# A change to a kernel

A Trainium2 kernel in raw Bass. Each change is traced through the code before it is run; then its result is given, and at the end why.

## The inputs

From the reference program:

~~~python
D_MODEL = 2048
BATCH = 1
SEQ = 256
DEPTH = 1
N_Q_HEADS = 16
N_KV_HEADS = 4
HEAD_DIM = 64
WINDOW = 128
ATTN_BLOCK = 128
N_BUCKETS = 32
MAX_DISTANCE = 128
GLA_HEADS = 4
GLA_DK = D_MODEL // 2 // GLA_HEADS
GLA_DV = D_MODEL // GLA_HEADS
GLA_LOWRANK = 16
GLA_NORMALIZER = 16.0
GLA_CHUNK = 64
D_FF = 5632
CONV_WIDTH = 3
EPS = 1e-6
NEG_INF = -1e30
ATTN_Q_W = N_Q_HEADS * HEAD_DIM
ATTN_KV_W = N_KV_HEADS * HEAD_DIM
GLA_K_W = GLA_HEADS * GLA_DK
GLA_V_W = GLA_HEADS * GLA_DV
IN_SPLITS = (ATTN_Q_W, ATTN_KV_W, ATTN_KV_W, GLA_K_W, GLA_K_W, GLA_V_W, GLA_V_W, GLA_LOWRANK, D_MODEL, D_MODEL)
D_IN = sum(IN_SPLITS)
kernel_name = "hybrid_swa_sink_gla_convffn_adaln"
_drawn_inputs = setup_inputs
def setup_inputs(seed: int = 0) -> dict:
    key = jax.random.key(seed)
    ks = jax.random.split(key, 24)
    f32 = jnp.float32
    L, D = DEPTH, D_MODEL
    def nrm(k, shape, scale):
        return jax.random.normal(k, shape, f32) * scale
    return {
        "x": nrm(ks[0], (BATCH, SEQ, D), 1.0),
        "c": nrm(ks[1], (BATCH, D), 1.0),
        "rel_bias_table": nrm(ks[2], (N_BUCKETS, N_Q_HEADS), 0.5),
        "w_ada": nrm(ks[3], (L, D, 6 * D), D ** -0.5),
        "b_ada": nrm(ks[4], (L, 6 * D), 0.02),
        "norm1_gain": 1.0 + nrm(ks[5], (L, D), 0.02),
        "w_in": nrm(ks[6], (L, D, D_IN), D ** -0.5),
        "q_norm_gain": 1.0 + nrm(ks[7], (L, HEAD_DIM), 0.02),
        "k_norm_gain": 1.0 + nrm(ks[8], (L, HEAD_DIM), 0.02),
        "attn_sinks": nrm(ks[9], (L, N_Q_HEADS), 0.5),
        "w_gk_up": nrm(ks[10], (L, GLA_LOWRANK, GLA_K_W), GLA_LOWRANK ** -0.5),
        "b_gk": nrm(ks[11], (L, GLA_K_W), 0.02),
        "gla_norm_gain": 1.0 + nrm(ks[12], (L, GLA_DV), 0.02),
        "w_branch_attn": nrm(ks[13], (L, ATTN_Q_W, D), ATTN_Q_W ** -0.5),
        "w_branch_gla": nrm(ks[14], (L, GLA_V_W, D), GLA_V_W ** -0.5),
        "w_out": nrm(ks[15], (L, D, D), D ** -0.5),
        "norm2_gain": 1.0 + nrm(ks[16], (L, D), 0.02),
        "w_ffn_up": nrm(ks[17], (L, D, 2 * D_FF), D ** -0.5),
        "ffn_conv_w": nrm(ks[18], (L, CONV_WIDTH, 2 * D_FF), CONV_WIDTH ** -0.5),
        "ffn_conv_b": nrm(ks[19], (L, 2 * D_FF), 0.02),
        "w_ffn_down": nrm(ks[20], (L, D_FF, D), D_FF ** -0.5),
    }
def setup_inputs(seed=0):
    import zlib
    import numpy as np
    out = dict(_drawn_inputs(seed))
    spreads = {}
    factors = {'norm1_gain': 5.208,
     'q_norm_gain': 8.0,
     'k_norm_gain': 8.0,
     'attn_sinks': 200.0,
     'b_gk': 8.0,
     'gla_norm_gain': 8.0,
     'norm2_gain': 14.109,
     'ffn_conv_b': 16.573,
     'rel_bias_table': 5.2}
    for name, (base, spread) in spreads.items():
        noise = np.random.default_rng([zlib.crc32(name.encode()), seed]).standard_normal(out[name].shape)
        drawn = base * np.exp(spread * noise) if base else spread * noise
        out[name] = __import__('jax').numpy.asarray(drawn.astype(out[name].dtype))
    for name, factor in factors.items():
        out[name] = (out[name] * factor).astype(out[name].dtype)
    return out
~~~

## The kernel

This version passes the check below. Parts that the changes do not touch are left out, as marked.

~~~python
from contextlib import ExitStack
import numpy as np
import concourse.bass as bass
from concourse import mybir
F32 = mybir.dt.float32
F32R = mybir.dt.float32r
ALU = mybir.AluOpType
ACT = mybir.ActivationFunctionType
AX = mybir.AxisListType
ds = bass.ds
P = 128
D = 2048
T = 256
KT = D // P
NB = 512
NT = NB // P
HQ, HKV, DH = 16, 4, 64
NBUCKETS, MAXDIST = 32, 128
GH, DK, DV, LR, CH = 4, 256, 512, 16, 64
FF = 5632
FT = FF // P
D_IN = 11792
EPS = 1e-6
MASKED = -1e30
C_AQ, C_AKV, C_GQ, C_GV, C_GR, C_GLR = 0, 1024, 1536, 3584, 5632, 7680
C_GA, C_GB = 7696, 9744
SLOTS = 4
AHEAD = 4
ADA_SLOTS = 4
ADA_W = 1024
ADA_COLS = ADA_W // P
U_GA3 = 24
U_QKV = 32
U_GQK = 56
U_GV = 88
U_GR = 120
U_MERGE = 152
MERGE_UNITS = 8 + 4 + 8
U_WOUT = U_MERGE + 4 * MERGE_UNITS
U_UP = U_WOUT + 32
UP_STEPS = FF // NB
U_DOWN = U_UP + 16 * UP_STEPS
DOWN_UNITS = FT // 2
UNITS = U_DOWN + 4 * DOWN_UNITS
QK_STEPS = ((55, 56, 52), (56, 58, 54), (58, 60, 56))
EARLY = 8
PE_PARTS = ((1, 3), (5, 7), (5, 7), (5, 7), (5, 7), (7,), (7,), (7,))
DVE_PARTS = tuple(tuple(p for p in range(EARLY) if p not in mine) for mine in PE_PARTS)
COLS_BEFORE = tuple(2 * sum(len(p) for p in DVE_PARTS[:q]) for q in range(9))
E_GATE1, E_GATE2 = 4, 8
MOD_TILE = (None, None, 48, 56, 32, 40, 64, 72, 80, 88)
WOUT_EXTRA = ((1, 2, 1, 2), (1, 1, 1, 2), (1, 1, 1, 2), ())
GATE2_FIRST = 12
def one_hot_distances():
    dist = P - 1 - np.arange(P)
    half = NBUCKETS // 2
    large = half + (np.log(np.maximum(dist, 1) / half) / np.log(MAXDIST / half) * (NBUCKETS - half)).astype(np.int64)
    bucket = np.where(dist < half, dist, np.minimum(large, NBUCKETS - 1))
    return (np.arange(NBUCKETS)[:, None] == bucket[None, :]).astype(np.float32)
def merged_free(n):
    return 8 + n // 2 + n % 2
def gate2_tile(d):
    if GATE2_FIRST <= d < GATE2_FIRST + KT:
        return d - GATE2_FIRST
    if GATE2_FIRST + KT < d <= GATE2_FIRST + 2 * KT:
        return d - GATE2_FIRST - 1
def second_unit_of(n):
    return (n // 3, n % 3) if n < 18 else (6 + n % 2, (n - 18) // 2)
class Run:
    def __init__(self, base, i=None, per=0):
        self.base, self.i, self.per = base, i, per
    def at(self, k=0):
        return self.base + k if self.i is None else self.i * self.per + (self.base + k)
    def slot(self, k):
        return (self.base + k) % SLOTS
    def landed(self, k):
        n = 16 * ((self.base + k) // SLOTS + 1)
        return n if self.i is None else self.i * (16 * self.per // SLOTS) + n
class Own:
    def __init__(self, eng, sem):
        self.eng, self.sem, self.n, self.i, self.per = eng, sem, 0, None, 0
    def __call__(self, instruction):
        instruction.then_inc(self.sem, 1)
        self.n += 1
        self.eng.wait_ge(self.sem, self.n if self.i is None else self.i * self.per + self.n)
    def note(self, instruction):
        instruction.then_inc(self.sem, 1)
        self.n += 1
    def enter(self, i, per):
        self.i, self.per, self.start = i, per, self.n
    def leave(self, turns):
        assert self.n - self.start == self.per, (self.n - self.start, self.per)
        self.n, self.i = self.start + turns * self.per, None
def layer(nc, x, c, rel, w_ada, b_ada, g1, w_in, qg, kg, sinks, wgk, bgk, ggla, wba, wbg, wo, g2,
          w_up, conv_w, conv_b, w_dn, onehot, out):
    rel_dram = nc.dram_tensor("bias_by_distance", (HQ, P + 1, P), F32, kind="Internal").ap()
    ga_dram = nc.dram_tensor("ga_before_shift", (4, P, 2, NB), F32, kind="Internal").ap()
# ... lines 98 to 107 left out
    KB = 1024
    base = 16512
    def sb(name, at, shape, dt=F32):
        return nc.alloc_sbuf_tensor_at(name, shape, dt, offset=base + int(at * KB))
# ... lines 112 to 189 left out
    acc_dn = sb("acc_dn", 192, [P, ADA_W])
    ident = sb("ident", 204, [P, P])
    ones = sb("ones", 204.5, [P, P])
    vec = sb("vec", 205, [P, 5, P])
    def small(name, row, col, shape):
        return sb(name, 205 + (row * P + col) * 4 / KB, shape)
# ... lines 196 to 204 left out
    snkrow = sb("snkrow", 131.25, [1, HQ])
    halves = sb("halves", 130.5, [P, P])
    keep = sb("keep", 133, [P, T])
    at = sb("at", 115, [P, 384])
    psum = nc.alloc_psum_tensor("ps", [P, 8, NB], F32)
    ps = psum[:, 0:4].rearrange("p (b c) (j t) -> p b (c j) t", b=2, t=T)
    b4 = psum[:, 4]
    b56 = psum[:, 5:7].rearrange("p c (j t) -> p (c j) t", t=T)
    b7 = psum[:, 7]
    ps_tok = psum[:, 0:4].rearrange("p (b a) n -> p b a n", b=2)
    b56_tok = psum[:, 5:7]
    modp = b4[:, 0:ADA_COLS]
    rs_b = psum[:, 0, 0:T]
    hi_b4 = b4[:, T:2 * T]
    V_BADA = vec[:, 0, 0:96]
    V_G1 = vec[:, 0, 96:112]
    V_C = vec[:, 0, 112:128]
    V_G2 = vec[:, 1, 88:104]
    V_BGK = vec[:, 1, 104:112]
    V_GG = vec[:, 1, 112:116]
    V_QG = vec[:, 1, 116:117]
    V_KG = vec[:, 1, 117:118]
    with ExitStack() as ctx:
        def sem(name):
            return ctx.enter_context(nc.semaphore(name))
# ... lines 230 to 242 left out
        xsq_done, n1_root, n1_rstd, xs_done = sem("xsq_done"), sem("n1_root"), sem("n1_rstd"), sem("xs_done")
        x_tr, xnT_ready = sem("x_tr"), sem("xnT_ready")
        early_full = [sem(f"early_full{i}") for i in range(EARLY)]
        col_done, col_pe, col_sum, col_taken = sem("col_done"), sem("col_pe"), sem("col_sum"), sem("col_taken")
# ... lines 247 to 279 left out
        def rows(dram, n):
            return dram.rearrange("(r f) -> r f", f=n)
        @block.sync
        def _(sp):
            def load(u, k, src):
                if u.base + k >= SLOTS:
                    sp.wait_ge(lo_done, u.at(k - SLOTS + 1))
                sp.dma_start(stage[:, u.slot(k)], src).then_inc(stage_full[u.slot(k)], 16)
            def load_rows(a, k, src, kt, col, to=ada):
                if a.base + k >= ADA_SLOTS:
                    sp.wait_ge(ada_done, a.at(k - ADA_SLOTS + 1))
                col = slice(col, col + ADA_W)
                rows = src[:, kt, col] if isinstance(kt, int) else src[:, ds(kt, 1), col].rearrange("p k n -> p (k n)")
                sp.dma_start(to[:, a.slot(k)], rows).then_inc(ada_full[a.slot(k)], 16)
            def load_mod(e, k, to=ada):
                load_rows(Run(KT * e), k, ada_k, k, MOD_TILE[e] * P, to)
# ... lines 296 to 315 left out
            def save_ga(b):
                sp.wait_ge(ga_out, b + 1)
                sp.dma_start(ga_dram[b], ga_sb[:, b]).then_inc(ga_saved, 16)
            def store(b, t):
                sp.wait_ge(outs_ready, 2 * b + t + 1)
                sp.dma_start(out_t[:, t, b * NB:(b + 1) * NB], outs[:, b, t]).then_inc(stored, 16)
            def gate_bias(dst, tile):
                return sp.dma_start(dst, b_ada[:, tile * P:tile * P + D].broadcast_to([P, D]))
# ... lines 324 to 413 left out
        def _(pool):
            own = Own(pool, pool_own)
            own(pool.memset(ident[:], 1.0))
            own(pool.affine_select(out=ident[:], in_=ident[:], compare_op=ALU.is_equal, fill=0.0, base=0,
                                   pattern=[[-1, P]], channel_multiplier=1))
            own(pool.memset(ones[:], 1.0))
            own(pool.memset(halves[:], 0.0))
            own(pool.memset(halves[0:DH, 0:DH], 1.0))
            own(pool.memset(halves[DH:P, DH:P], 1.0))
            pool.memset(eps[:], EPS).then_inc(consts, 1)
            pool.wait_ge(consts, 1)
            pool.wait_ge(bias_in, 16)
            pool.affine_select(out=bias[:, :, P:2 * P], in_=bias[:, :, P:2 * P], compare_op=ALU.is_ge, fill=MASKED,
                               base=0, pattern=[[0, HQ], [-1, P]], channel_multiplier=1).then_inc(bias_ready, 1)
            pool.wait_ge(bias_ready, 1)
            pool.affine_select(out=bias[:, :, 0:P], in_=bias[:, :, 0:P], compare_op=ALU.is_gt, fill=MASKED,
                               base=0, pattern=[[0, HQ], [1, P]], channel_multiplier=-1).then_inc(bias_ready, 1)
            pool.wait_ge(bias_ready, 2)
            pool.wait_ge(z_sb, 8)
            own(pool.memset(keep[:], 1.0))
            pool.memset(keep[:].rearrange("p (c t) -> p c t", t=CH)[:, :, 0:1], 0.0).then_inc(keep_ready, 1)
            pool.wait_ge(keep_ready, 1)
            pool.wait_ge(pv_done, 4)
            pool.wait_ge(p_ready, 4)
            pool.wait_ge(ps_free[0], 6)
            pool.wait_ge(ps_free[1], 5)
            pool.memset(at[:], 0.0).then_inc(at_zero, 1)
            pool.wait_ge(at_zero, 1)
            for h in range(GH):
                if h:
                    pool.wait_ge(o_ps, h)
                    pool.wait_ge(at_ready, 2 * h)
                pool.tensor_copy(gvh[:].rearrange("p a n -> p (a n)"),
                                 gv[:, h].rearrange("p a n -> p (a n)")).then_inc(gvh_ready, 1)
                pool.wait_ge(gvh_ready, h + 1)
                pool.wait_ge(at_sb, h + 1)
                pool.affine_select(out=at[:, 0:T], in_=at[:, 0:T], compare_op=ALU.is_ge, fill=0.0, base=0,
                                   pattern=[[1, T]], channel_multiplier=-1).then_inc(at_ready, 1)
                pool.wait_ge(at_ready, 2 * h + 1)
                pool.affine_select(out=at[:, T:T + P], in_=at[:, T:T + P], compare_op=ALU.is_ge, fill=0.0, base=0,
                                   pattern=[[1, P]], channel_multiplier=-1).then_inc(at_ready, 1)
                pool.wait_ge(osq_done, h + 1)
                own(pool.tensor_tensor(osq[:, 0:2], osq[:, 0:2], osq[:, 2:4], ALU.add))
                pool.tensor_tensor(osq[:, 0], osq[:, 0], osq[:, 1], ALU.add).then_inc(osq_sum, 1)
        @block.scalar
        def _(act):
            own = Own(act, act_own)
            def hi(u, k):
                act.wait_ge(stage_full[u.slot(k)], u.landed(k))
                if u.base + k >= SLOTS:
                    act.wait_ge(used, u.at(k - SLOTS + 1))
                act.activation(w_hi[:, u.slot(k)], stage[:, u.slot(k)], ACT.Copy).then_inc(hi_done, 1)
            def rstd_of(dst, src, n):
                own(act.activation(dst, src, ACT.Ln, scale=1.0 / n, bias=eps[:, 0:1]))
                return act.activation(dst, dst, ACT.Exp, scale=-0.5)
# ... lines 469 to 481 left out
            def x_from(n):
                b7_pair = b7.rearrange("p (a t) -> p a t", a=2)
                dst, src = ((xnT[:, 0:4], ps[:, 0]), (xnT[:, 4:8], ps[:, 1]), (xnT[:, 8:12], b56),
                            (xnT[:, 12:14], b7_pair), (xnT[:, 14:16], b7_pair))[n]
                act.wait_ge(x_tr, n + 1)
                act.activation(dst, src, ACT.Copy).then_inc(xnT_ready, 1)
            u = Run(0)
            def xa_hi(pair):
                pairs, slot = slice(2 * pair, 2 * pair + 2), slice(2 * (pair % 2), 2 * (pair % 2) + 2)
                act.wait_ge(col_taken, pair // 2 + 1)
                act.wait_ge(xnT_ready, (1, 2, 3, 5)[pair // 2])
                if pair >= 2:
                    act.wait_ge(xa_ready, pair - 1)
# ... lines 495 to 510 left out
            def ga_away(b, out2, done):
                act.wait_ge(used, done)
                if b == 0:
                    act.wait_ge(x_tr, 5)
                act.activation(ga_sb[:, b], out2, ACT.Copy).then_inc(ga_out, 1)
# ... lines 516 to 531 left out
            def tables():
                act.dma_start(relt[:], rel).then_inc(misc_in, 16)
                act.dma_start(hot[:], onehot).then_inc(misc_in, 16)
                act.dma_start(snkrow[:], sinks).then_inc(misc_in, 16)
                act.dma_start(wgk_s[:], wgk[0]).then_inc(misc_in, 16)
# ... lines 537 to 608 left out
            def decays(h):
                act.activation(eg[:], lg[:, 2 * h:2 * h + 2], ACT.Exp, scale=1 / 16).then_inc(gla_exp, 1)
                act.activation(en[:], lg[:, 2 * h:2 * h + 2], ACT.Exp, scale=-1 / 16).then_inc(gla_exp, 1)
            def cross_decays(h):
                act.wait_ge(gla_arg, h + 1)
                act.activation(kx[:], kx[:], ACT.Exp, scale=1 / 16).then_inc(gla_exp, 1)
                act.activation(qx[:], qx[:], ACT.Exp, scale=1 / 16).then_inc(gla_exp, 1)
            def probs_out(g):
                act.wait_ge(p_tr, g + 1)
                own(act.activation(pt[:, 0], b7, ACT.Copy))
                act.activation(pt[:, 1:3], b56, ACT.Copy).then_inc(pt_ready, 1)
            def attended_hi(g):
                act.wait_ge(pv_done, g + 1)
                act.activation(ya_hi[:, 2 * g:2 * g + 2].rearrange("p t (n q) -> p t n q", n=2),
                               b7.rearrange("p (n t q) -> p t n q", n=2, t=2), ACT.Copy).then_inc(yahi_done, 1)
            def exps(g, between):
                act.wait_ge(m_ready, g + 1)
                for t in range(NT):
                    own(act.activation(p0[:, t], p0[:, t], ACT.Exp, bias=nmx[:, 0, t:t + 1], accum_out=rsum[:, 0, t:t + 1]))
                hi(*between)
                for t in range(NT):
                    own(act.activation(p1[:, t], p1[:, t], ACT.Exp, bias=nmx[:, 1, t:t + 1], accum_out=rsum[:, 1, t:t + 1]))
                act.activation(esk[:], esk[:], ACT.Exp).then_inc(exped, 1)
# ... lines 632 to 703 left out
            def merged_hi(i):
                act.wait_ge(m_tr, i + 1)
                act.activation(m_hi[:, 4 * i:4 * i + 4], b56, ACT.Copy).then_inc(mhi_done, 1)
# ... lines 707 to 732 left out
            def x1_turned(b):
                act.wait_ge(x1_tr, b + 1)
                act.activation(x1T[:, 4 * b:4 * b + 4], ps[:, 1] if b == 3 else b56, ACT.Copy).then_inc(x1T_ready, 1)
# ... lines 736 to 761 left out
            with act.Fori(0, UP_STEPS) as i:
                for b, cv in enumerate((cva, cvb)):
                    u = Run(U_UP + 8 * b, i, 16)
                    act.wait_ge(used, u.at(8))
                    act.activation(up[:], psum[:, 4 * (1 - b):4 * (2 - b), T:2 * T], ACT.Copy).then_inc(lo_half, 1)
                    for k in range(8):
                        hi(u, 8 + AHEAD + k)
# ... lines 769 to 786 left out
        def _(dve):
            own = Own(dve, dve_own)
            TT, TS, STT = dve.tensor_tensor, dve.tensor_scalar, dve.scalar_tensor_tensor
            def lo(u, k):
                dve.wait_ge(hi_done, u.at(k + 1))
                TT(w_lo[:, u.slot(k)], stage[:, u.slot(k)], w_hi[:, u.slot(k)].bitcast(F32), ALU.subtract).then_inc(lo_done, 1)
# ... lines 793 to 801 left out
            def take_mod(e):
                dve.wait_ge(mod_red, e + 1)
                m = slice(MOD_TILE[e], MOD_TILE[e] + ADA_COLS)
                TT(mod[:, m], modp, V_BADA[:, m], ALU.add).then_inc(mod_ready, 1)
            def take_ga_col(e):
                dve.wait_ge(mod_red, e + 1)
                dve.tensor_copy(ga_col[:, 8 * e:8 * e + 8], modp).then_inc(mod_ready, 1)
            def take_gate(e, dst, half, banks):
                dve.wait_ge(mod_red, e + 1)
                lo_cols, hi_cols = (slice(half * ADA_W + n * NB, half * ADA_W + (n + 1) * NB) for n in range(2))
                own(TT(dst[:, lo_cols], banks[0], dst[:, lo_cols], ALU.add))
                TT(dst[:, hi_cols], banks[1], dst[:, hi_cols], ALU.add).then_inc(mod_ready, 1)
# ... lines 814 to 832 left out
            def take_scale(q):
                tiles = slice(4 * q, 4 * q + 4)
                dve.wait_ge(col_sum, q + 1)
                own(TT(a1[:, tiles], b4[:, 0:4], V_G1[:, tiles], ALU.mult))
                TT(a1[:, tiles], a1[:, tiles], b1[:, tiles], ALU.add).then_inc(col_taken, 1)
            def take_shift(q):
                tiles = slice(4 * q, 4 * q + 4)
                dve.wait_ge(col_sum, 4 + q + 1)
                TT(mod[:, tiles], b4[:, 0:4], V_BADA[:, tiles], ALU.add).then_inc(col_taken, 1)
            def low_half(pair, there, ready):
                pairs, slot = slice(2 * pair, 2 * pair + 2), slice(2 * (pair % 2), 2 * (pair % 2) + 2)
                dve.wait_ge(there, pair + 1)
                TT(h_lo[:, pairs], hr[:, slot], h_hi[:, pairs].bitcast(F32), ALU.subtract).then_inc(ready, 1)
            def xa_lo(pair):
                low_half(pair, xahi_done, xa_ready)
            def h_of(pair):
                low_half(pair, hhi_done, h_ready)
# ... lines 850 to 944 left out
            def attended_lo(g):
                dve.wait_ge(yahi_done, g + 1)
                TT(ya_lo[:, 2 * g:2 * g + 2].rearrange("p t (n q) -> p t n q", n=2),
                   b7.rearrange("p (n t q) -> p t n q", n=2, t=2),
                   ya_hi[:, 2 * g:2 * g + 2].rearrange("p t (n q) -> p t n q", n=2).bitcast(F32), ALU.subtract).then_inc(ya_ready, 1)
# ... lines 950 to 966 left out
            def soft_probs(g):
                dve.wait_ge(exped, g + 1)
                own(TT(rsum[:], rsum[:], esk[:], ALU.add))
                own(dve.reciprocal(rsum[:], rsum[:]))
                own(TT(p0[:], p0[:], rsum[:, 0].unsqueeze(2).broadcast_to([P, NT, P]), ALU.mult))
                TT(p1[:], p1[:], rsum[:, 1].unsqueeze(2).broadcast_to([P, NT, 2 * P]), ALU.mult).then_inc(p_ready, 1)
# ... lines 973 to 1046 left out
                lo(u, 10)
                dve.wait_ge(rsg_ready, n + 1)
                for j in range(NT):
                    f = STT(out=yt[:, j], in0=b56[:, j], scalar=V_GG[:, j:j + 1], in1=rsg[:], op0=ALU.mult, op1=ALU.mult)
                    own.note(f) if j < NT - 1 else own(f)
                lo(u, 11)
                dve.wait_ge(ps_free[par], 6 + n // 2 + n % 2)
                TT(yt[:], yt[:], sil[:], ALU.mult).then_inc(yt_ready, 1)
                if n == GH - 1:
                    lo(Run(U_MERGE), AHEAD)
                dve.wait_ge(yghi_done, n + 1)
                TT(yg_lo[:, 4 * n:4 * n + 4], yt[:], yg_hi[:, 4 * n:4 * n + 4].bitcast(F32), ALU.subtract).then_inc(yg_ready, 1)
            take_mod(2)
            def merged_lo(i):
                dve.wait_ge(mhi_done, i + 1)
                TT(m_lo[:, 4 * i:4 * i + 4], b56, m_hi[:, 4 * i:4 * i + 4].bitcast(F32), ALU.subtract).then_inc(m_done, 1)
            for i in range(4):
                a = Run(KT * (3 + i))
                first = U_MERGE + i * MERGE_UNITS
                n = 3 * i
                if i:
                    dve.wait_ge(mrg_ready, i)
                for j in range(NT):
                    f = TS(diag[:, j * P:(j + 1) * P], ident[:], ga_col[:, NT * i + j:NT * i + j + 1], None, ALU.mult)
                f.then_inc(diag_ready, 1)
                for k in range(AHEAD, 8 + AHEAD):
                    if i or k > AHEAD:
                        lo(Run(first), k)
                    times_c(a, k - 4, k - 4, first=k == 4)
                    if i and k == AHEAD + 3:
                        merged_lo(i - 1)
                    if k == AHEAD + 4:
                        dve.wait_ge(ga_row, i + 1)
                        dve.wait_ge(ga_in, 16 * (i + 1))
                        TT(sig_a[:], sig_a[:], b4.unsqueeze(1).broadcast_to([P, 2, NB]), ALU.add).then_inc(ga_added, 1)
                for k in range(AHEAD, 4 + AHEAD - 1):
                    lo(Run(first + 8), k)
                    times_c(a, 4 + k, 4 + k)
                dve.wait_ge(used, first + 12)
                dve.wait_ge(siga_done, i + 1)
                TT(mrg[:], ps_tok[:, n % 2], sig_a[:], ALU.mult).then_inc(ps_free[n % 2], 1)
                lo(Run(first + 8), 4 + AHEAD - 1)
                times_c(a, 4 + 4 + AHEAD - 1, 4 + 4 + AHEAD - 1)
                for k in range(AHEAD, 8 + AHEAD - 1):
                    lo(Run(first + 12), k)
                    if k < 8:
                        times_c(a, 8 + k, 8 + k)
                dve.wait_ge(used, first + 20)
                dve.wait_ge(ps_free[(1 + n) % 2], merged_free(n))
                TT(mrg2[:], ps_tok[:, (1 + n) % 2], sig_b[:], ALU.mult).then_inc(ps_free[(1 + n) % 2], 1)
                dve.wait_ge(ps_free[n % 2], merged_free(n + 1))
                dve.wait_ge(ps_free[(1 + n) % 2], merged_free(n + 2))
                TT(mrg[:], mrg[:], mrg2[:], ALU.add).then_inc(mrg_ready, 1)
                lo(Run(first + 12), 8 + AHEAD - 1)
                if i in (0, 3):
                    take_mod(3 + i)
                else:
                    dve.wait_ge(gate1_in, 16)
                    take_gate(3 + i, gate1, i - 1, (b4, b7))
            a = Run(KT * 7)
            kt = 0
            for b in range(4):
                par = (1 + b) % 2
                cols = slice(b * NB, (b + 1) * NB)
                u = Run(U_WOUT + 8 * b)
                for k in range(AHEAD, 7 + AHEAD):
                    lo(u, k)
                    for _ in range(WOUT_EXTRA[b][k - 4] if k < 8 and WOUT_EXTRA[b] else 0):
                        times_c(a, kt, kt, first=kt == 0)
                        kt += 1
                    if b == 0 and k == AHEAD + 3:
                        merged_lo(3)
                    if b == 3 and k == AHEAD + 5:
                        take_mod(7)
                        dve.wait_ge(mod_ready, 8)
                        own(STT(out=a2[:], in0=mod[:, 4 * KT:5 * KT], scalar=1.0, in1=V_G2, op0=ALU.add, op1=ALU.mult))
                dve.wait_ge(x_back[b], 16)
                dve.wait_ge(mod_ready, 6)
                if b < 3:
                    dve.wait_ge(used, u.at(8))
                    TT(gated[:], ps_tok[:, par], gate1[:, cols].unsqueeze(1).broadcast_to([P, 2, NB]), ALU.mult).then_inc(ps_free[par], 1)
                    dve.wait_ge(ps_free[par], 14 + (b + 1) // 2)
                    TT(x1[:, :, cols], gated[:], x1[:, :, cols], ALU.add).then_inc(x1_done, 1)
                else:
                    dve.wait_ge(wout_half, 1)
                    own(TT(gated[:, 0], ps_tok[:, par, 0], gate1[:, cols], ALU.mult))
                    TT(x1[:, 0, cols], gated[:, 0], x1[:, 0, cols], ALU.add).then_inc(x1_half, 1)
                    dve.wait_ge(used, u.at(8))
                    TT(gated[:, 1], ps_tok[:, par, 1], gate1[:, cols], ALU.mult).then_inc(ps_free[par], 1)
                    dve.wait_ge(ps_free[par], 14 + (b + 1) // 2)
                    TT(x1[:, 1, cols], gated[:, 1], x1[:, 1, cols], ALU.add).then_inc(x1_done, 1)
                dve.wait_ge(x1_done, b + 1)
                if b < 3:
                    lo(u, 7 + AHEAD)
            dve.wait_ge(x1sq_done, 8)
            dve.tensor_reduce(rs2[:], ssq[:], AX.X, ALU.add).then_inc(n2_sum, 1)
            lo(Run(U_WOUT + 24), 7 + AHEAD)
            dve.wait_ge(n2_rstd, 1)
            own(dve.reciprocal(rs2[:], rs2[:]))
            for t in range(2):
                f = TS(diag2[:, t * P:(t + 1) * P], ident[:], rs2[:, t:t + 1], None, ALU.mult)
            f.then_inc(diag2_done, 1)
            def h2_f(pair):
                if pair >= 2:
                    dve.wait_ge(h2_ready, pair - 1)
                dve.wait_ge(x1T_ready, pair // 2 + 1)
                for j in range(2):
                    kt = 2 * pair + j
                    f = STT(out=xr[:, kt % 4], in0=x1T[:, kt], scalar=a2[:, kt:kt + 1], in1=rs_b, op0=ALU.mult, op1=ALU.mult)
                    own.note(f) if j == 0 else f.then_inc(h2f, 1)
            def h2_lo_of(pair):
                dve.wait_ge(h2f, pair + 1)
                dve.wait_ge(h2hi_done, pair + 1)
                for j in range(2):
                    kt = 2 * pair + j
                    f = STT(out=h2[:, kt, 1], in0=xr[:, kt % 4], scalar=mod[:, 3 * KT + kt:3 * KT + kt + 1],
                            in1=h2[:, kt, 0].bitcast(F32), op0=ALU.add, op1=ALU.subtract)
                    own.note(f) if j == 0 else f.then_inc(h2_ready, 1)
            dve.wait_ge(rs_row, 1)
            for pair in range(8):
                h2_f(pair)
                if pair:
                    h2_lo_of(pair - 1)
            h2_lo_of(7)
            for k in range(AHEAD, 8 + AHEAD):
                lo(Run(U_UP), k)
            with dve.Fori(0, UP_STEPS) as i:
                own.enter(i, 2 * 7)
                for b, cv in enumerate((cva, cvb)):
                    par = (1 + b) % 2
                    u = Run(U_UP + 8 * b, i, 16)
                    dve.wait_ge(lo_half, i * 2 + (b + 1))
                    TT(up[:], psum[:, 4 * (1 - b):4 * (2 - b), 0:T], up[:], ALU.add).then_inc(ps_free[par], 1)
                    for k in range(8):
                        lo(u, 8 + AHEAD + k)
                        if k < 2:
                            tiles = (2 * k, 2 * k + 1)
                            dve.wait_ge(cv0, i * 8 + (4 * b + 2 * k + 2))
                            for j in tiles:
                                f = STT(out=cv[:, j, 1:T], in0=up[:, j, 0:T - 1], scalar=vec[:, 3, ds(i * NT + (b * FT + j), 1)],
                                        in1=cv[:, j, 1:T], op0=ALU.mult, op1=ALU.add)
                                own.note(f) if j % 2 == 0 else own(f)
                            for j in tiles:
                                f = STT(out=cv[:, j, 2:T], in0=up[:, j, 0:T - 2], scalar=vec[:, 2, ds(i * NT + (b * FT + j), 1)],
                                        in1=cv[:, j, 2:T], op0=ALU.mult, op1=ALU.add)
                                f.then_inc(cv_done, 1) if j == NT - 1 else own.note(f)
                        if k == 3 and b == 1:
                            dve.wait_ge(cv_done, i * 2 + 2)
                            dve.wait_ge(sil_done, i + 1)
                            TT(cvb[:], cva[:], cvb[:], ALU.mult).then_inc(gf_done, 1)
                        if k == 5 and b == 1:
                            dve.wait_ge(ghi_done, i + 1)
                            TT(g_lo[:, ds(i * NT, NT)], cvb[:], g_hi[:, ds(i * NT, NT)].bitcast(F32), ALU.subtract).then_inc(g_ready, 1)
                own.leave(UP_STEPS)
            def block_out(b):
                cols = slice(b * NB, (b + 1) * NB)
                dve.wait_ge(mod_ready, E_GATE2 + 1 + b // 2)
                for t in range(2):
                    if t == 0:
                        dve.wait_ge(down_half, b + 1)
                    else:
                        dve.wait_ge(used, U_DOWN + (b + 1) * DOWN_UNITS)
                    own(TT(ytmp[:, b % 2, t], psum[:, 2 * ((b + 2) % 4) + t], gate2[:, cols], ALU.mult))
                    TT(outs[:, b, t], ytmp[:, b % 2, t], x1[:, t, cols], ALU.add).then_inc(outs_ready, 1)
            for d in range(8 + AHEAD, 4 * DOWN_UNITS):
                lo(Run(U_DOWN), d)
                n = gate2_tile(d)
                if n is not None:
                    times_c(Run(KT * E_GATE2), n, n % KT, acc_dn, n % KT == 0, ada_dn)
                if d == 28:
                    dve.wait_ge(gate2_in, 16)
                    take_gate(E_GATE2, gate2, 0, (psum[:, 0], psum[:, 1]))
                if d == 33:
                    block_out(0)
                if d == 46:
                    block_out(1)
                if d == 52:
                    take_gate(E_GATE2 + 1, gate2, 1, (psum[:, 2], psum[:, 3]))
                if d == 68:
                    block_out(2)
            block_out(3)
        @block.tensor
        def _(pe):
            def mm(out, lhsT, rhs, start, stop=False):
                return pe.matmul(out, lhsT, rhs, start=start, stop=stop, skip_group_check=True)
            def up_unit(u, k, b):
                pe.wait_ge(lo_done, u.at(k + 1))
                s = u.slot(k)
                for q in range(2):
                    kt = 2 * k + q
                    for j in range(NT):
                        cols = slice(j * P, (j + 1) * P)
                        bank = psum[:, 4 * (1 - b) + j]
                        mm(bank, w_hi[:, s, q, cols], h2[:, kt].rearrange("p a t -> p (a t)"), kt == 0)
                        f = mm(bank[:, T:2 * T], w_lo[:, s, q, cols], h2[:, kt, 0], False, kt == KT - 1)
                f.then_inc(used, 1)
            def token_unit(u, k, out2, xh, xl, last, half_done=None):
                pe.wait_ge(lo_done, u.at(k + 1))
                s = u.slot(k)
                order = [(q, t) for q in range(2) for t in range(2)]
                if half_done is not None:
                    order = [(q, t) for t in range(2) for q in range(2)]
                for q, t in order:
                    kt = 2 * k + q
                    tok = slice(t * P, (t + 1) * P)
                    mm(out2[:, t], xh[:, kt, tok], w_hi[:, s, q], kt == 0)
                    mm(out2[:, t], xl[:, kt, tok], w_hi[:, s, q], False)
                    f = mm(out2[:, t], xh[:, kt, tok], w_lo[:, s, q], False, last and q == 1)
                    if half_done is not None and (q, t) == (1, 0):
                        f.then_inc(half_done, 1)
                f.then_inc(used, 1)
            def unit(u, k, par, xh, xl, last, kind="feature"):
                pe.wait_ge(lo_done, u.at(k + 1))
                s = u.slot(k)
                for q in range(2):
                    kt = 2 * k + q
                    end = last and q == 1
                    if kind in ("feature", "keys+values"):
                        for j in range(NT if kind == "feature" else 2):
                            cols = slice(j * P, (j + 1) * P)
                            o = ps[:, par, j] if par < 2 else b56[:, j]
                            mm(o, w_hi[:, s, q, cols], xh[:, kt], kt == 0 and j % 2 == 0)
                            mm(o, w_hi[:, s, q, cols], xl[:, kt], False)
                            f = mm(o, w_lo[:, s, q, cols], xh[:, kt], False, end)
                    if kind == "keys+values":
                        for t in range(2):
                            o = ps[:, par, 2 + t]
                            tok = slice(t * P, (t + 1) * P)
                            mm(o, xh[:, kt, tok], w_hi[:, s, q, T:2 * T], kt == 0 and t == 0)
                            mm(o, xl[:, kt, tok], w_hi[:, s, q, T:2 * T], False)
                            f = mm(o, xh[:, kt, tok], w_lo[:, s, q, T:2 * T], False, end)
                    if kind == "token":
                        for t in range(2):
                            o = ps_tok[:, par, t]
                            tok = slice(t * P, (t + 1) * P)
                            mm(o, xh[:, kt, tok], w_hi[:, s, q], kt == 0)
                            mm(o, xl[:, kt, tok], w_hi[:, s, q], False)
                            f = mm(o, xh[:, kt, tok], w_lo[:, s, q], False, end)
                f.then_inc(used, 1)
            def free(par, n):
                pe.wait_ge(ps_free[par], n)
            def reduce_mod(e):
                pe.wait_ge(ada_done, (e + 1) * KT)
                if e:
                    pe.wait_ge(mod_ready, e)
                for j in range(ADA_COLS):
                    f = mm(b4[:, j:j + 1], acc[:, j * P:(j + 1) * P], ones[:, 0:1], True, True)
                f.then_inc(mod_red, 1)
            def reduce_early(q):
                for part in PE_PARTS[q]:
                    for r in range(2):
                        reduce_rows(q, part, r)
            def reduce_rows(q, part, r):
                first = part == PE_PARTS[q][0] and r == 0
                if first and q:
                    pe.wait_ge(col_taken, q)
                pe.wait_ge(early_full[part], 16 * (q + 1))
                kt = 2 * part + r
                for j in range(NT):
                    f = mm(b4[:, j:j + 1], early[:, part, r, j * P:(j + 1) * P], cact[:, kt:kt + 1], first and j == 0)
                if r == 1:
                    f.then_inc(col_pe, 1)
            def after_first(n):
                q, step = (n + 6) // 6, n % 6
                if q > 7:
                    return
                rows = [(part, r) for part in PE_PARTS[q] for r in range(2)]
                if step < 4 and step >= 4 - len(rows):
                    reduce_rows(q, *rows[step - 4 + len(rows)])
                if step == 4:
                    sum_early(q)
            def sum_early(q):
                pe.wait_ge(col_done, COLS_BEFORE[q + 1])
                for j in range(NT):
                    f = mm(b4[:, j:j + 1], colacc[:, q % 2, j * P:(j + 1) * P], ones[:, 0:1], False, True)
                f.then_inc(col_sum, 1)
            def spread_mod(e, sums, banks):
                pe.wait_ge(ada_done, (e + 1) * KT)
                pe.wait_ge(mod_ready, e)
                mm(banks[0], ones[:], sums[:, 0:NB], True, True)
                mm(banks[1], ones[:], sums[:, NB:2 * NB], True, True).then_inc(mod_red, 1)
            pe.wait_ge(consts, 1)
            pe.wait_ge(c_in, 16 * 3)
            pe.transpose(b7[:, 0:P], vrows[:, 0, :], ident[:]).then_inc(vec_tr, 1)
            pe.wait_ge(cact_ready, 1)
            reduce_early(0)
            def turn_x(kt):
                pe.wait_ge(xs_done, 2 if kt < 4 else 4)
                if kt == 12:
                    pe.wait_ge(vec_ready, 1)
                if kt == 14:
                    pe.wait_ge(xnT_ready, 4)
                dst = ps[:, kt // 4, kt % 4] if kt < 8 else b56[:, kt - 8] if kt < 12 else b7[:, kt % 2 * T:(kt % 2 + 1) * T]
                for t in range(2):
                    f = pe.transpose(dst[:, t * P:(t + 1) * P], x_tok[:, t, kt * P:(kt + 1) * P], ident[:])
                if kt in (3, 7, 11, 13, 15):
                    f.then_inc(x_tr, 1)
            for kt in range(8):
                turn_x(kt)
            def head_sums(b):
                pe.wait_ge(qk_sq, b + 1)
                if b:
                    free(0, 1)
                if b == 2:
                    pe.wait_ge(qk_rstd, 2)
                for j in range(0, NT if b else 2, 2):
                    dst = ps[:, 0, j:j + 2] if b else b7.rearrange("p (j t) -> p j t", j=2)
                    f = mm(dst, halves[:], sq[:, j:j + 2], True, True)
                f.then_inc(qk_sum, 1)
            def first_unit(n):
                if n < U_GA3:
                    k, b = n // 3, n % 3
                    token_unit(Run(n - k), k, (b56_tok, ps_tok[:, 0], ps_tok[:, 1])[b], h_hi, h_lo, k == 7)
                else:
                    token_unit(Run(U_GA3), n - U_GA3, b56_tok, h_hi, h_lo, n == U_QKV - 1)
            def second_unit(n):
                k, b = second_unit_of(n)
                unit(Run(U_QKV + n - k), k, b, h_hi, h_lo, k == 7, "feature" if b else "keys+values")
            sum_early(0)
            for kt in range(8, 14):
                turn_x(kt)
            for n in range(U_GA3):
                if n % 3 == 0:
                    pe.wait_ge(xa_ready, n // 3 + 1)
                if n < 3:
                    pe.wait_ge(xnT_ready, (3, 1, 2)[n])
                first_unit(n)
                if n == 2:
                    turn_x(14)
                    turn_x(15)
                after_first(n)
            pe.wait_ge(ga_out, 1)
            for n in range(U_GA3, U_QKV):
                first_unit(n)
                if n == 26:
                    pe.wait_ge(vec_in, 16 * 11)
                    for m, r in enumerate((118, 88, 88, 88)):
                        pe.transpose(b7[:, m * P:m * P + r], vrows[0:r, 1 + m, :], ident[0:r, 0:r]).then_inc(vec_tr, 1)
                after_first(n)
            for n in range(24):
                k, b = second_unit_of(n)
                pe.wait_ge(h_ready, k + 1)
                if n < 3:
                    pe.wait_ge(ga_out, n + 2)
                second_unit(n)
                after_first(U_QKV + n)
                if n == 16:
                    pe.wait_ge(misc_in, 16 * 5)
                    pe.wait_ge(vec_ready, 2)
                    mm(b7[0:HQ, 0:P], relt[:], hot[:], True, True).then_inc(rel_ps, 1)
                    mm(b7[:, P:P + HQ], ones[0:1, :], snkrow[:], True, True).then_inc(snk_ps, 1)
                if n == 20:
                    pe.wait_ge(snk_ready, 1)
                    head_sums(0)
                if n == 23:
                    head_sums(1)
            pe.wait_ge(wgl_ready, 1)
            pe.wait_ge(col_taken, 8)
            o = b4[0:LR, T:2 * T]
            for kt in range(KT):
                mm(o, wgl_hi[:, kt], h_hi[:, kt], kt == 0)
                mm(o, wgl_hi[:, kt], h_lo[:, kt], False)
                f = mm(o, wgl_lo[:, kt], h_hi[:, kt], False, kt == KT - 1)
            f.then_inc(glr_ps, 1)
            head_sums(2)
            def scores(g):
                for t in range(NT):
                    half = t % 2
                    rows = slice(DH * half, DH * (half + 1))
                    q = qT[rows, 2 * g + t // 2]
                    kk = (kT if g % 2 == half else kS)[rows, g // 2]
                    mm(b56[:, 2 * half + t // 2], q[:, P:2 * P], kk, True, True)
                    o = b7[:, (t // 2) * P:(t // 2 + 1) * P] if half == 0 else b4[:, T + (t // 2) * P:T + (t // 2 + 1) * P]
                    f = mm(o, q[:, 0:P], kk[:, 0:P], True, True)
                f.then_inc(scored, 1)
            def probs_back(g):
                pe.wait_ge(p_ready, g + 1)
                for t in range(NT):
                    pe.transpose(b7[:, t * P:(t + 1) * P], p0[:, t], ident[:])
                for kb in range(2):
                    for t in range(NT):
                        f = pe.transpose(b56[:, 2 * kb + t // 2, (t % 2) * P:(t % 2 + 1) * P], p1[:, t, kb * P:(kb + 1) * P], ident[:])
                f.then_inc(p_tr, 1)
            def attend(g):
                pe.wait_ge(pt_ready, g + 1)
                for half in range(2):
                    rows = slice(DH * half, DH * (half + 1))
                    vals = [vt[:, kb, g * DH:(g + 1) * DH] for kb in range(2)]
                    probs = [pt[:, n].rearrange("p (h q) -> p h q", q=P)[:, half:NT:2] for n in range(3)]
                    mm(b7[rows, 0:T], vals[0], probs[0], True, True)
                    mm(b7[rows, T:2 * T], vals[0], probs[1], True)
                    f = mm(b7[rows, T:2 * T], vals[1], probs[2], False, True)
                f.then_inc(pv_done, 1)
            for n in range(4):
                par = (1 + n) % 2
                u = Run(U_GQK + 8 * n)
                free(par, (3 + n) // 2 if par == 0 else 1 + n // 2)
                for k in range(8):
                    unit(u, k, par, h_hi, h_lo, k == 7)
                    if n == 2 and k == 4:
                        pe.wait_ge(glrT_sb, 1)
                        pe.wait_ge(qk_rstd, 3)
                        pe.wait_ge(ps_free[0], 2)
                        pe.wait_ge(snk_ready, 1)
                        for m in range(8):
                            if m == 6:
                                pe.wait_ge(z_sb, 4)
                            zp = b56[:, m] if m < 4 else b7[:, (m - 4) * T:(m - 3) * T] if m < 6 else b56[:, m - 6]
                            mm(zp, wgk_s[:, m * P:(m + 1) * P], glrT[:], True, True).then_inc(z_ps, 1)
                    if n == 3 and k == 4:
                        pe.wait_ge(k_swapped, 32)
                        pe.wait_ge(z_sb, 8)
                        scores(0)
            for g in range(4):
                par = (1 + g) % 2
                u = Run(U_GV + 8 * g)
                free(par, (7 + g) // 2)
                for k in range(8):
                    unit(u, k, par, h_hi, h_lo, k == 7, "token")
                    if g == 0 and k == 0:
                        pe.wait_ge(m_ready, 1)
                        reduce_mod(0)
                    if k == 1:
                        probs_back(g)
                    if k == 2:
                        attend(g)
                    if k == 4 and g < 3:
                        pe.wait_ge(ya_ready, g + 1)
                        pe.wait_ge(mod_ready, 1)
                        scores(g + 1)
            for n in range(GH):
                par = (1 + n) % 2
                u = Run(U_GR + 8 * n)
                free(par, 5 + (n + 1) // 2)
                for k in range(2):
                    unit(u, k, par, h_hi, h_lo, False)
                    if n == 0 and k == 0:
                        reduce_mod(1)
                pe.wait_ge(ya_ready, 4)
                pe.wait_ge(gla_ready, n + 1)
                lo64, hi64 = slice(0, CH), slice(CH, P)
                for rows, c0, w, keys, k0, queries, q0 in (
                        (lo64, 0, CH, ki, 0, qd, 0), (lo64, CH, CH, kx, 0, qd, CH), (lo64, 2 * CH, 2 * CH, kx, 0, qx, 0),
                        (lo64, T, CH, ki, 2 * CH, qd, 2 * CH), (lo64, T + CH, CH, kx, 2 * CH, qd, 3 * CH),
                        (hi64, CH, CH, ki, CH, qd, CH), (hi64, 2 * CH, CH, kx, CH, qd, 2 * CH), (hi64, 3 * CH, CH, kx, CH, qx, 2 * CH),
                        (hi64, T + CH, CH, ki, 3 * CH, qd, 3 * CH)):
                    for q in range(2):
                        f = mm(b7[rows, c0:c0 + w], keys[:, q, k0:k0 + CH], queries[:, q, q0:q0 + w], q == 0, q == 1)
                f.then_inc(at_ps, 1)
                for k in range(2, 5):
                    unit(u, k, par, h_hi, h_lo, False)
                pe.wait_ge(at_ready, 2 * n + 2)
                pe.wait_ge(gvh_ready, n + 1)
                for j in range(NT):
                    cols = slice(j * P, (j + 1) * P)
                    mm(b56[:, j], gvh[:, 0, cols], at[:, 0:T], j % 2 == 0)
                    f = mm(b56[:, j, P:T], gvh[:, 1, cols], at[:, T:T + P], False, True)
                f.then_inc(o_ps, 1)
                for k in range(5, 7):
                    unit(u, k, par, h_hi, h_lo, False)
                pe.wait_ge(osq_sum, n + 1)
                pe.wait_ge(mod_ready, 2)
                mm(hi_b4, ones[:], osq[:, 0], True, True).then_inc(oss_ps, 1)
                unit(u, 7, par, h_hi, h_lo, True)
            pe.wait_ge(rsg_ready, 4)
            reduce_mod(2)
            def merged_back(i):
                pe.wait_ge(mrg_ready, i + 1)
                for j in range(NT):
                    for t in range(2):
                        f = pe.transpose(b56[:, j, t * P:(t + 1) * P], mrg[:, t, j * P:(j + 1) * P], ident[:])
                f.then_inc(m_tr, 1)
            for i in range(4):
                first = U_MERGE + i * MERGE_UNITS
                for b, (units, xh, xl) in enumerate(((8, h_hi, h_lo), (4, ya_hi, ya_lo), (8, yg_hi, yg_lo))):
                    n = 3 * i + b
                    par = (1 + n) % 2
                    free(par, 7 + (n + 1) // 2)
                    if b == 2:
                        pe.wait_ge(yg_ready, 4)
                    for k in range(units):
                        token_unit(Run(first), k, ps_tok[:, par], xh, xl, k == units - 1)
                        if b == 0 and k == 1:
                            if i:
                                merged_back(i - 1)
                            pe.wait_ge(diag_ready, i + 1)
                            pe.wait_ge(mod_ready, 3 + i)
                            mm(b4, ones[:], diag[:], True, True).then_inc(ga_row, 1)
                    first += units
                pe.wait_ge(ga_added, i + 1)
                if i in (0, 3):
                    reduce_mod(3 + i)
                else:
                    spread_mod(3 + i, acc, (b4, b7))
            def x1_turn(b):
                pe.wait_ge(x1_done, b + 1)
                if b == 0:
                    pe.wait_ge(m_done, 4)
                elif b < 3:
                    pe.wait_ge(x1T_ready, b)
                for j in range(NT):
                    for t in range(2):
                        cols = slice((NT * b + j) * P, (NT * b + j + 1) * P)
                        f = pe.transpose((ps[:, 1] if b == 3 else b56)[:, j, t * P:(t + 1) * P], x1[:, t, cols], ident[:])
                f.then_inc(x1_tr, 1)
            for b in range(4):
                par = (1 + b) % 2
                u = Run(U_WOUT + 8 * b)
                free(par, 13 + (b + 1) // 2)
                for k in range(8):
                    if b == 0:
                        pe.wait_ge(m_done, 4 if k >= 6 else k // 2 + 1)
                    token_unit(u, k, ps_tok[:, par], m_hi, m_lo, k == 7, wout_half if b == 3 and k == 7 else None)
                    if b and k == 3:
                        x1_turn(b - 1)
                    if b == 0 and k == 1:
                        merged_back(3)
                    if b == 3 and k == 4:
                        reduce_mod(7)
            x1_turn(3)
            pe.wait_ge(diag2_done, 1)
            pe.wait_ge(ps_free[0], 16)
            mm(rs_b, ones[:], diag2[:], True, True).then_inc(rs_row, 1)
            pe.wait_ge(x1T_ready, 3)
            pe.wait_ge(mod_ready, 8)
            with pe.Fori(0, UP_STEPS) as i:
                for b in range(2):
                    par = (1 + b) % 2
                    u = Run(U_UP + 8 * b, i, 16)
                    free(par, i + (15 + b))
                    for k in range(8):
                        if b == 0:
                            pe.wait_ge(h2_ready, k + 1)
                        up_unit(u, k, b)
            for b in range(4):
                u = Run(U_DOWN + DOWN_UNITS * b)
                if b % 2 == 0:
                    pe.wait_ge(ps_free[1 - b // 2], 26 + b // 2)
                if b >= 2:
                    pe.wait_ge(mod_ready, E_GATE2 + b - 1)
                for k in range(DOWN_UNITS):
                    if b == 0 and k % 2 == 0:
                        pe.wait_ge(g_ready, k // 2 + 1)
                    out2 = psum[:, 2 * ((b + 2) % 4):2 * ((b + 2) % 4) + 2]
                    token_unit(u, k, out2, g_hi, g_lo, k == DOWN_UNITS - 1, down_half if k == DOWN_UNITS - 1 else None)
                    if b == 1 and k == 3:
                        pe.wait_ge(ps_free[0], 27)
                        spread_mod(E_GATE2, acc_dn, (psum[:, 0], psum[:, 1]))
                    if b == 2 and k == 3:
                        spread_mod(E_GATE2 + 1, acc_dn, (psum[:, 2], psum[:, 3]))
_INS = ["x", "c", "rel_bias_table", "w_ada", "b_ada", "norm1_gain", "w_in", "q_norm_gain", "k_norm_gain",
        "attn_sinks", "w_gk_up", "b_gk", "gla_norm_gain", "w_branch_attn", "w_branch_gla", "w_out",
        "norm2_gain", "w_ffn_up", "ffn_conv_w", "ffn_conv_b", "w_ffn_down"]
def kernel(**inputs):
    import concourse.bacc as bacc
    from concourse.bass_utils import run_bass_kernel_spmd
    nc = bacc.Bacc("TRN2", target_bir_lowering=False, num_devices=1)
    arrays = {f"in_{name}": np.ascontiguousarray(inputs[name]) for name in _INS}
    arrays["in_onehot"] = one_hot_distances()
    args = [nc.dram_tensor(n, a.shape, mybir.dt.from_np(a.dtype), kind="ExternalInput").ap() for n, a in arrays.items()]
    out = nc.dram_tensor("out", (1, T, D), F32, kind="ExternalOutput").ap()
    layer(nc, *args, out)
    r = run_bass_kernel_spmd(nc, [arrays], core_ids=[0])
    return r.results[0]["out"]
~~~

## The check

Each version is built for the chip and then run in the instruction-level simulator with its race detector on. The run must end, and the outputs must be finite and agree with the reference within bounds. A version can fail by a data race, a semaphore race, a deadlock, NaN or inf, wrong values, a read of memory that it has not written, or a refusal by the build. The simulator fills memory that was never written with NaN and refuses most reads of bytes that still belong to an earlier tile.

## Change 1, to the kernel above

~~~diff
--- before.py
+++ after.py
@@ -1229,6 +1229,9 @@
         def _(pe):
             def mm(out, lhsT, rhs, start, stop=False):
                 return pe.matmul(out, lhsT, rhs, start=start, stop=stop, skip_group_check=True)
+            def keep_busy(bank, n):
+                for _ in range(n):
+                    mm(bank[:, 0:P], ones[:], halves[:], True, True)
             def up_unit(u, k, b):
                 pe.wait_ge(lo_done, u.at(k + 1))
                 s = u.slot(k)
@@ -1328,7 +1331,9 @@
             pe.wait_ge(consts, 1)
             pe.wait_ge(c_in, 16 * 3)
             pe.transpose(b7[:, 0:P], vrows[:, 0, :], ident[:]).then_inc(vec_tr, 1)
+            keep_busy(psum[:, 3], 8)
             pe.wait_ge(cact_ready, 1)
+            keep_busy(psum[:, 3], 8)
             reduce_early(0)
             def turn_x(kt):
                 pe.wait_ge(xs_done, 2 if kt < 4 else 4)
@@ -1343,6 +1348,7 @@
                     f.then_inc(x_tr, 1)
             for kt in range(8):
                 turn_x(kt)
+            keep_busy(psum[:, 5], 6)
             def head_sums(b):
                 pe.wait_ge(qk_sq, b + 1)
                 if b:
@@ -1363,8 +1369,11 @@
                 k, b = second_unit_of(n)
                 unit(Run(U_QKV + n - k), k, b, h_hi, h_lo, k == 7, "feature" if b else "keys+values")
             sum_early(0)
+            keep_busy(psum[:, 5], 2)
             for kt in range(8, 14):
                 turn_x(kt)
+            pe.wait_ge(xnT_ready, 1)
+            keep_busy(psum[:, 0], 4)
             for n in range(U_GA3):
                 if n % 3 == 0:
                     pe.wait_ge(xa_ready, n // 3 + 1)
@@ -1563,10 +1572,13 @@
                         merged_back(3)
                     if b == 3 and k == 4:
                         reduce_mod(7)
+            keep_busy(b7, 5)
             x1_turn(3)
+            keep_busy(b7, 5)
             pe.wait_ge(diag2_done, 1)
             pe.wait_ge(ps_free[0], 16)
             mm(rs_b, ones[:], diag2[:], True, True).then_inc(rs_row, 1)
+            keep_busy(b7, 10)
             pe.wait_ge(x1T_ready, 3)
             pe.wait_ge(mod_ready, 8)
             with pe.Fori(0, UP_STEPS) as i:
~~~

### Trace

1. The hunks, in the diff's order.
   - `keep_busy(bank, n)`: n matmuls into 128 columns of a bank, with `ones` as stationary operand, `halves` as moving operand, start and stop true, and no semaphore.
   - 8 on bank 3 after the first transpose, and 8 more after `cact_ready`.
   - 6 on bank 5 after `turn_x(7)`, and 2 more after `sum_early(0)`.
   - After `turn_x(13)`: a new `pe.wait_ge(xnT_ready, 1)`, then 4 on bank 0.
   - On `b7` (bank 7): 5 before `x1_turn(3)`, 5 after it, 10 after `rs_row`.

2. Operand legality. `ones` and `halves` are [P, P] F32 in SBUF by the default of `sb`. The output is 128 partitions by 128 fp32 columns, 512 bytes of a 2 KiB bank. `head_sums` multiplies with `halves` and `spread_mod` with `ones`. SBUF operands, fp32 and a single-bank output satisfy the matmul rules.

3. Are the operands written before the first call? The pool runs `own(pool.memset(ones...))` and three `own(pool.memset(halves...))`, each followed by its own wait, before `pool.memset(eps...).then_inc(consts, 1)`. PE passes `pe.wait_ge(consts, 1)` first. All 128 rows of `halves` are covered by the zero memset. Closed.

4. Bank 3, 16 matmuls. The transpose just issued writes bank 7 and `reduce_early(0)` writes bank 4, so the open column sum keeps its bits. Bank 3's next printed writer is `turn_x(6)`, where `ps[:, 1, 2:4]` is bank 3. TensorE matmuls complete in program order. Its first printed reader, `x_from(1)`, waits `x_tr` 2, signalled at kt 7, after all of them. The transposes overwrite all 512 columns.

5. Bank 5, 6 then 2. `b56` is banks 5 and 6, so bank 5 holds tiles 8 and 9. Both calls precede `turn_x(8)`. `x_from(2)` waits `x_tr` 3, signalled at kt 11. `sum_early(0)` accumulates in bank 4, whose flags another bank's start cannot clear, since the PSUM page of the Trainium skill limits the clear to the 2 KiB bank. Closed.

6. Does the new wait hang? `x_from(0)` needs only `x_tr` 1, signalled at kt 3. PE passes kt 3 before the wait, and the increment depends on nothing after it. The loop's n=0 already demands `xnT_ready` 3. Value 1 is met by `x_from(0)`, the first printed increment on ACT.

7. Bank 0, 4 matmuls. `x_from(0)` reads `ps[:, 0]`, banks 0 and 1; `xnT_ready` 1 follows that read. The next use is `first_unit(1)`: `ps_tok[:, 0]`, kt 0 with start true on both t, which clears the scratch bits and overwrites. No reader sees the scratch.

8. Bank 7 late: is an old reader still active? The last printed readers are `take_gate` for e=4 and e=5, with banks `(b4, b7)`. Their increments raise `mod_ready` to 5 and 6. PE ran `reduce_mod(6)` after waiting 6 and `reduce_mod(7)` after waiting 7, both before the new calls. Closed for printed readers.

9. Bank 7 afterwards. `x1_turn(3)` writes `ps[:, 1]`, banks 2 and 3; `rs_b` is bank 0. In the up loop, b=0 writes banks 4 to 7: `mm(bank, ..., kt == 0)` covers 512 columns with start true at kt 0, so bank 7 is rewritten before ACT copies its upper half after `used` 8. The last ten follow the `rs_row` increment, so DVE's `rs_b` read can run beside them, but in bank 0 against bank 7.

10. Is `halves` still intact late? It sits at 130.5 to 131 KiB, outside the 204 KiB constants; printed `snkrow` at 131.25, `keep` at 133 and `at` from 115 to 116.5 miss it. Allocations at lines 112 to 189 are left out, and something there may reuse those bytes. The product is discarded, so stale finite bytes change nothing; an unordered writer would be a race. That is the main uncertainty, and no write with a printed address overlaps.

11. Hidden ACT square outputs might also use PSUM; no printed line puts them in banks 3, 5 or 7. Added PE time moves no count, because `keep_busy` increments nothing.

12. Weighing. The printed PSUM accesses are closed by `xnT_ready`, `mod_ready` and start flags. The riskiest new access is the late read of `halves` after `rs_row`, beside the DVE and ACT writes of norm 2. Its printed address clears every printed neighbour, and its product is erased by the start matmul at kt 0. The forecast is a pass, with a race over reused bytes as the alternative.

Verdict before the run: it passes the check (chance of passing: 66 in 100).

### Result

The version read memory that it had not written, or went out of bounds.

~~~text
RuntimeError: Attempt to read data for sbuf tensor halves_142 (id: 99) accessed memory that's potentially conflicting with
  - gate1_103 (line 111, 
~~~

## Trying a fix

The message says that a read of `halves_142` (id 99) touches bytes in conflict with `gate1_103`; line 111 belongs to `gate1`, and the rest is cut. `halves` holds 130.5 to 131 KiB. The placement of `gate1` is left out, but likely covers those bytes. The last original use of `halves` is `head_sums(2)`, before the GLA projections. `gate1` is then written by `take_gate(3 + i, gate1, ...)` at i = 1 and 2, and read by the W_out products. The added calls on `b7` around `x1_turn(3)` and after `rs_row` read `halves` through `mm(bank[:, 0:P], ones[:], halves[:], True, True)`, long after that. The moving operand must live to the end. `ones`, at 204.5 to 205 KiB, does: `spread_mod` still reads it in the down projection. Changing the helper mends all calls at once.

~~~diff
--- before.py
+++ after.py
@@ -1232,5 +1232,5 @@
             def keep_busy(bank, n):
                 for _ in range(n):
-                    mm(bank[:, 0:P], ones[:], halves[:], True, True)
+                    mm(bank[:, 0:P], ones[:], ones[:], True, True)
             def up_unit(u, k, b):
                 pe.wait_ge(lo_done, u.at(k + 1))
~~~

`ones` is [P, P] F32, is written before `consts` reaches 1, and is needed unchanged by the late sums, so no call reads reused bytes. The product is a finite 128 and is overwritten by start matmuls or transposes. No count, wait or space total changes. What remains is that a left-out ACT or DVE access to bank 7 could race with the scratch writes, hidden so far by this refusal. The printed accesses are ordered, so a pass is likely. Chance of passing: 88 in 100.

The patched version passed the check.

The pass bears out the misread, and the check found no further fault behind it; it was not run on a chip. The patch cures the fault, since every filler matmul now takes both operands from `ones`, live into the down projection. It adds no wait and gives up no call or bank of the change. The early calls did not need the swap, and no other printed place needs mending. The try guessed at the left-out placement of `gate1` and said so. Its remark that line 111 belongs to `gate1` is wrong: by the printed line counts, line 111 is `return nc.alloc_sbuf_tensor_at(name, shape, dt, offset=base + int(at * KB))` in the helper `sb`, which also places `halves`, so the number says nothing of where `gate1` lies.

## Why change 1 failed

The rule is the check's: most reads of bytes that hold another tile's data are refused, this matmul's among them, whatever becomes of the result. Before the change, the order of use protected these lines: every printed read of `halves` came in `head_sums`, before the gate was computed, so a later buffer could take the bytes.

On a chip (not run) only the checker objects, as far as printed lines show. `reduce_mod(7)` waits `mod_ready` 7, after both `gate1` writes, so the read has no printed racing writer. The product lands in bank 7, which the up loop overwrites at `kt == 0`.

The trace in hindsight. Step 10 went wrong. It raised the right question about `halves` late in the kernel, then answered it with "The product is discarded, so stale finite bytes change nothing; an unordered writer would be a race." It assumed that only a race could fail, although the check says that most reads of another tile's bytes are refused. Step 12 repeated this by naming a race as the alternative; the alternative was the misread.

Step 3 proved the bytes written only for the first call, and nothing extended that to the late calls.

The printed code gives `halves` a fixed offset and no reader after `head_sums(2)`, in a kernel that places buffers by hand, while `ones` is still read for `rs_b` and by `spread_mod` in the down projection. That made the late operand suspect. The offset of `gate1` is in the part left out, so the overlap itself could not be computed. The PSUM steps 4, 5, 7, 8 and 9 agree with the printed lines, and the patched version passed with those writes unchanged.

To carry over. When added matmuls read a hand-placed constant later than its last existing use, check that its bytes have not been given to a later buffer; a discarded product does not excuse the read under this check.
